# A change to a kernel

A Trainium2 kernel in raw Bass. Each change is traced through the code before it is run; then its result is given, and at the end why.

## The inputs

From the reference program:

~~~python
D_MODEL = 1024
BATCH = 1
SEQ = 512
DEPTH = 1
CHUNK = 64
N_META = 16
Q_BLOCK = 128
EPS = 1e-6
ROPE_THETA = 10000.0
CONV_W = 256
CONV_K = 3
MLA_HEADS = 8
QK_NOPE = 64
QK_ROPE = 32
QK_HEAD = QK_NOPE + QK_ROPE
V_HEAD = 64
MLA_W = MLA_HEADS * V_HEAD
Q_RANK = 256
KV_RANK = 128
RET_HEADS = 4
RET_HEAD = 64
RET_W = RET_HEADS * RET_HEAD
D_MIX = CONV_W + MLA_W + RET_W
IN_SPLITS = (CONV_W, CONV_W, CONV_W, CONV_W, Q_RANK, KV_RANK, QK_ROPE, MLA_W, RET_W, RET_W, RET_W, RET_W)
D_IN = int(np.sum(IN_SPLITS))
IN_OFFSETS = tuple(int(o) for o in np.cumsum(IN_SPLITS)[:-1])
MEM_LEN = 256
GLA_HEADS = 4
GLA_DK = D_MODEL // 8
GLA_DV = D_MODEL // 4
GLA_GATE_RANK = 16
GLA_GATE_TEMP = 16.0
GLA_CHUNK = 64
DSA_HEADS = 8
DSA_KV_HEADS = 2
DSA_HEAD_DIM = 128
IDX_HEADS = 8
IDX_DIM = 64
IDX_TOPK_MAX = 256
MEM_HEADS = 4
MEM_HEAD_DIM = D_MODEL // 4
N_GROUPS = 4
EXPERTS_PER_GROUP = 4
N_EXPERTS = N_GROUPS * EXPERTS_PER_GROUP
EXPERT_TOPK = 2
D_EXPERT = D_MODEL // 4
def setup_inputs(seed=0):
    out = dict(first_inputs(seed))
    for name, value in second_inputs(seed + 1).items():
        if name != "x":
            out[name + "_2"] = value
    return out
def setup_inputs(seed=0):
    import zlib
    import numpy as np
    out = dict(_drawn_inputs(seed))
    spreads = {}
    factors = {'conv_b': 3.946,
     'q_a_norm': 5.877,
     'kv_a_norm': 3.555,
     'q_norm': 8.0,
     'k_norm': 4.273,
     'g_mem_2': 6.32,
     'gla_norm_2': 31.957,
     'dsa_q_norm_2': 28.918,
     'dsa_k_norm_2': 26.239,
     'idx_k_norm_2': 14.692,
     'mem_q_norm_2': 8.0,
     'mem_k_norm_2': 7.805,
     'b_r1_2': 61.921,
     'b_r2_2': 56.877,
     'b_gla_a2_2': 3.387,
     'g_ffn_2': 8.0}
    for name, (base, spread) in spreads.items():
        noise = np.random.default_rng([zlib.crc32(name.encode()), seed]).standard_normal(out[name].shape)
        drawn = base * np.exp(spread * noise) if base else spread * noise
        out[name] = jnp.asarray(drawn.astype(out[name].dtype))
    for name, factor in factors.items():
        out[name] = (out[name] * factor).astype(out[name].dtype)
    return out
~~~

## The kernel

This version passes the check below. Parts that the changes do not touch are left out, as marked.

~~~python
from contextlib import ExitStack
import numpy as np
import concourse.bass as bass
from concourse import mybir
F32 = mybir.dt.float32
F32R = mybir.dt.float32r
ALU = mybir.AluOpType
ACTF = mybir.ActivationFunctionType
X = mybir.AxisListType.X
P = 128
D = 1024
KC = D // P
SEQ = 512
NT = SEQ // P
N_META = 16
L = SEQ + N_META
EPS = 1e-6
CHUNK = 64
QKN, QKR, VH = 64, 32, 64
QKH = QKN + QKR
MLA_H = 8
RET_H, RET_D = 4, 64
MEM = 256
GLA_H, GLA_DV = 4, 256
# ... lines 25 to 28 left out
N_EXP = 16
# ... lines 30 to 55 left out
    def done(self, *keys):
        self.count[self.section] += 1
        for key in keys:
            assert key not in self.at, key
            self.at[key] = (self.section, self.count[self.section])
        return self.sems[self.section], 1
    def after(self, *key):
        section, value = self.known.get(key, (self.section, 1)) if not self.ends else self.known[key]
        return self.sems[section], value
    def end_of(self, section):
        return self.sems[section], self.ends.get(section, 1)
def weight_items(w):
    items = {}
    def add(name, src, cols, chunks=KC, per=2):
        n = sum(b - a for a, b in cols)
        units = []
        for k0 in range(0, chunks, per):
            pieces, at = [], 0
            for a, b in cols:
                pieces.append((at, at + b - a, src[P * k0:P * (k0 + per), a:b].rearrange("(k p) n -> p k n", p=P)))
                at += b - a
            units.append((list(range(k0, k0 + per)), n, pieces))
        items[name] = units
# ... lines 79 to 114 left out
    branch(2, w["w_o_mem_2"])
    for n in range(2):
# ... lines 117 to 122 stand in the diff
SMALL = ("k_rope", "small2")
BY_FEATURE = ("conv_a", "conv_b", "latent", "mla_z", "gla_q", "gla_k", "idx_q")
META_ROW = ("w_ukv0", "w_ukv1")
META_COLS = {"ret_qk": slice(256, 512), "ret_vz": slice(0, 256)}
# ... lines 127 to 152 left out
    order = [("mla_transposes", 0), ("mla_transposes", 1)]
# ... lines 154 to 175 left out
    last = item("w_out1")
# ... lines 177 to 179 left out
    for i, step in enumerate(these):
# ... lines 181 to 185 left out
def make_order():
    order = [("constants",), ("norm", "h")]
# ... lines 188 to 222 left out
    last = [[("part", "w_out21", u, b) for u in range(KC // 2)] for b in range(NT)]
    order += last[0]
    order += [last[1][0], ("r_turn", 0), last[1][1], ("r_stat", 0), ("r_logits", 0)] + last[1][2:]
    order += [last[2][0], ("r_turn", 1), last[2][1], ("r_stat", 1), ("r_logits", 1), ("route", 0)] + last[2][2:] + [("rank", 0)]
    order += [last[3][0], ("r_turn", 2), ("pos", 0), last[3][1], ("r_stat", 2), ("r_logits", 2), ("route", 1)] + last[3][2:]
    order += [("r_turn", 3), ("rank", 1), ("pos", 1), ("r_stat", 3), ("r_logits", 3), ("route", 2), ("rank", 2), ("pos", 2)]
# ... lines 229 to 235 stand in the diff
NORMS = {"h": "ln_w", "h2": "g_mix_2", "mem": "g_mem_2"}
def program(nc, w, out, known):
    order = make_order()
    items = weight_items(w)
    units, first_unit = [], {}
    for step in order:
# ... lines 242 to 244 left out
    x_rows = nc.dram_tensor("x_rows", (N_EXP * E_ROWS, D), F32, kind="Internal").ap()
    mem_keys = nc.dram_tensor("mem_keys", (P, 8 * MEM), F32, kind="Internal").ap()
    mem_vals = nc.dram_tensor("mem_vals", (P, 2 * D), F32, kind="Internal").ap()
    y_rows = nc.dram_tensor("y_rows", (N_EXP * E_ROWS, D), F32, kind="Internal").ap()
    with ExitStack() as ctx:
        base = 16512
        def sb(name, shape, at_kb, dt=F32):
            assert base + at_kb * 1024 + 4 * int(np.prod(shape[1:])) <= nc.sbuf_usable_end, name
            return nc.alloc_sbuf_tensor_at(name, shape, dt, offset=base + round(at_kb * 32) * 32)
        def semaphore(name):
            return ctx.enter_context(nc.semaphore(name))
        ps = ctx.enter_context(nc.psum_tensor("ps", [P, 8, 512], F32))
# ... lines 257 to 264 left out
        x1 = sb("x1", [P, NT, D], 113)
        gains = sb("gains", [P, 64], 129)
        ident = sb("ident", [P, P], 129.25)
# ... lines 268 to 272 left out
        sm = sb("sm", [P, 4, 32], 134)
        SC = 134.5
# ... lines 275 to 378 left out
        xs_over = sb("xs_over", [P, NT, D], 48)
        zeros_over = sb("zeros_over", [P, D], 64)
        xrT = sb("xrT", [P, 2, KC, P], SC + 57.5)
        RS = SC + 65.5
# ... lines 383 to 389 left out
        base16 = sb("base16", [P, 16], RS + 3.0625)
        rank = sb("rank", [P, 4], RS + 3.125)
        r_hot = sb("r_hot", [P, NT, 16], RS + 3.25)
        r_one = sb("r_one", [P, NT, 16], RS + 3.5)
        r_at = sb("r_at", [P, NT, 16], RS + 3.75)
        rt = sb("rt", [P, 16, 16], RS + 4)
        r_e4 = sb("r_e4", [P, NT, 16], RS + 5)
        pos = sb("pos", [P, NT, 2], RS + 5.25, mybir.dt.uint32)
        over = sb("over", [P, 1], RS + 5.3125, mybir.dt.int32)
        count = sb("count", [P, 1], RS + 5.34375)
        share = sb("share", [P, 2, 4], RS + 5.375)
        rs_sq = sb("rs_sq", [P, 4, 4], RS + 5.40625)
        xe = sb("xe", [P, X_BUFS, D], 81)
        xeT = sb("xeT", [P, 2, KC, P], 93)
        ye = sb("ye", [P, 2, D], 101)
# ... lines 405 to 411 stand in the diff
        gla_in = semaphore("gla_in")
        mem_landed = semaphore("mem_landed")
        mem_spilled, mem_back = semaphore("mem_spilled"), semaphore("mem_back")
        route_in = semaphore("route_in")
        gu_in = [semaphore(f"gu_in{i}") for i in range(E_SETS)]
        dn_in = [semaphore(f"dn_in{i}") for i in range(E_SETS)]
        xe_in = [semaphore(f"xe_in{i}") for i in range(X_BUFS)]
        ye_out = [semaphore(f"ye_out{i}") for i in range(2)]
        scattered = semaphore("scattered")
        filled, straight = semaphore("filled"), semaphore("straight")
        over_start, over_filled = semaphore("over_start"), semaphore("over_filled")
# ... lines 423 to 428 stand in the diff
            total[g % RAW_SLOTS] += 16 * len(pieces)
            landed.append(total[g % RAW_SLOTS])
        const_in = semaphore("const_in")
        mask_in = semaphore("mask_in")
        gains_in = [semaphore(f"gains_in{i}") for i in range(2)]
        zeroed = semaphore("zeroed")
        x_in = semaphore("x_in")
        rope_in = semaphore("rope_in")
        decay_in = semaphore("decay_in")
        stored = semaphore("stored")
        LAST = "combined"
        sections = sections_of(order)
        PE = Progress(nc, ctx, "tensor", sections, known)
        ACT = Progress(nc, ctx, "scalar", sections, known)
        DVE = Progress(nc, ctx, "vector", sections, known)
# ... lines 444 to 490 left out
        def expert_rows(rows, e, b=0):
            return rows.rearrange("(r e) d -> e r d", e=N_EXP)[e, P * b:P * b + P, :]
# ... lines 493 to 502 left out
        def load_up(eng, e, s, landed):
            for i, name in enumerate(("w_gate_2", "w_up_2")):
                eng.dma_start(gu[s][:, i, :, :], w[name][0, e].rearrange("(p k) n -> p k n", k=KC)).then_inc(landed, 16)
        def load_down(eng, e, s, landed):
            eng.dma_start(dn[s][:, :, :], w["w_down_2"][0, e].rearrange("(p c) n -> p c n", c=2)).then_inc(landed, 16)
# ... lines 508 to 586 left out
        def _(sp):
# ... lines 588 to 615 left out
            fill_at = range(first_unit["ret_vz"], first_unit["w_out1"] + 4)
            names = {first_unit[name] + u: (name, u) for name in first_unit for u in range(n_units(name))}
            for g, (chunks, n, pieces) in enumerate(units):
# ... lines 619 to 621 left out
                for a, b, src in pieces:
                    sp.dma_start(slot[:, :, a:b], src).then_inc(w_landed[g % RAW_SLOTS], 16)
# ... lines 624 to 631 stand in the diff
                    if names[g] == ("gla_v0", 0):
                        sp.wait_ge(*ACT.after("mkT", KC - 1))
# ... lines 634 to 646 left out
            for e in range(X_BUFS):
                sp.dma_start(xe[:, e, :], expert_rows(x_rows, e)).then_inc(xe_in[e], 16)
# ... lines 649 to 651 left out
            for e in range(N_EXP + 1):
                if e + E_SETS < N_EXP:
                    sp.wait_ge(*PE.after("up", e))
                    load_up(sp, e + E_SETS, e % E_SETS, gu_in[e % E_SETS])
                if e + X_BUFS < N_EXP:
                    sp.wait_ge(*PE.after("xT", e, 1))
                    sp.dma_start(xe[:, e % X_BUFS, :], expert_rows(x_rows, e + X_BUFS)).then_inc(xe_in[e % X_BUFS], 16)
                if e == 0:
                    continue
# ... lines 661 to 672 stand in the diff
            pool.memset(g_rows[:, :], 0.0).then_inc(zeroed, 1)
# ... lines 674 to 678 left out
            def split_low(upto):
                for g in range(fill[0], upto):
# ... lines 681 to 683 left out
                    hi, lo = split_slot(g)
                    pool.tensor_tensor(lo[:, 0:a], raw[:, g % RAW_SLOTS, 0:a], hi[:, 0:a].bitcast(F32),
                                       ALU.subtract).then_inc(*POOL.done(("w_lo", g)))
                fill[0] = max(fill[0], upto)
            def mla_norm_keys(t):
# ... lines 689 to 692 left out
                pool.tensor_tensor(x3, x3, ss[0:rows, 4, at:at + 8].unsqueeze(2).to_broadcast([rows, MLA_H, QKH]),
                                   ALU.mult).then_inc(*POOL.done(("hn1", "k", t)))
                pool.wait_ge(*POOL.after("hn1", "k", t))
                pool.tensor_tensor(x3, x3, qk_gain[0:rows, 1, :].unsqueeze(1).to_broadcast([rows, MLA_H, QKH]),
# ... lines 697 to 703 stand in the diff
                    for i in range(2):
# ... lines 705 to 714 stand in the diff
                        pool.dma_start(expert_rows(x_rows, e, b), zeros_over[:, :]).then_inc(over_filled, 16)
                    pool.wait_ge(over_filled, 16 * len(OVER))
                    for t in range(NT):
                        for i in range(2):
# ... lines 719 to 742 stand in the diff
                elif step == "barrier":
                    barrier(pool, a[0])
                    POOL.section = a[0]
                elif step == "route_start":
                    pool.wait_ge(*PE.after("m_O", NT * MEM_H - 1))
                    pool.memset(all_ones[:, :], float(N_EXP)).then_inc(*POOL.done(("all_ones",)))
# ... lines 749 to 752 left out
                elif step == "pos":
# ... lines 754 to 759 stand in the diff
            readers = {b: [] for b in range(8)}
            def claim(bank, *who):
                for engine, key in readers[bank]:
                    pe.wait_ge(*engine.after(*key))
                readers[bank] = list(who)
# ... lines 765 to 1109 left out
            def mem_values(j):
                h, t = divmod(j, NT)
                pe.wait_ge(*ACT.after("m_PT", j))
                for c in range(2):
# ... lines 1114 to 1116 left out
                    for b in range(2):
                        mm = pe.matmul(ps[:, bank, P * t:P * t + P], mv[:, b, 2 * P * h + P * c:2 * P * h + P * (c + 1)],
                                       m_probT[:, j % 2, P * b:P * b + P], start=(b == 0), stop=(b == 1))
                mm.then_inc(*PE.done(("m_O", j)))
            def r_turn(t):
# ... lines 1122 to 1124 left out
                for k in range(KC):
                    tr = pe.transpose(ps[:, 4 + k // 4, P * (k % 4):P * (k % 4) + P], x1[:, t, P * k:P * k + P], ident[:, :])
                tr.then_inc(*PE.done(("xrT", t)))
            def r_logits(t):
# ... lines 1129 to 1132 left out
                for k in range(KC):
                    mm = pe.matmul(ps[:, 6, 20 * t:20 * t + 20], xrT[:, t % 2, k, :], w_rg[:, k, :], start=(k == 0),
                                   stop=(k == KC - 1), skip_group_check=True)
# ... lines 1136 to 1142 stand in the diff
                    pe.wait_ge(*DVE.after("pos0", i - 1))
                pe.wait_ge(*DVE.after("r_hot", i))
                for t in BLOCKS[i]:
                    for b in range(t + 1):
                        mm = pe.matmul(ps[:, 7, 16 * t:16 * t + 16], (before_t if b == t else all_ones)[:, :], r_hot[:, b, :],
                                       start=(b == 0), stop=(b == t), skip_group_check=True)
                mm.then_inc(*PE.done(("ranked", i)))
                if i == len(BLOCKS) - 1:
                    claim(6, (DVE, ("over",)))
                    for t in range(NT):
                        mm = pe.matmul(ps[:, 6, 80:96], all_ones[:, :], r_hot[:, t, :], start=(t == 0), stop=(t == NT - 1),
                                       skip_group_check=True)
                    mm.then_inc(*PE.done(("counts",)))
            def x_turn(e):
# ... lines 1157 to 1159 left out
                for k in range(KC):
                    tr = pe.transpose(ps[:, k // 4, P * (k % 4):P * (k % 4) + P], xe[:, e % X_BUFS, P * k:P * k + P], ident[:, :])
                    if k % 4 == 3:
                        tr.then_inc(*PE.done(("xT", e, k // 4)))
            def up_product(bank, s, i):
                for k in range(KC):
                    mm = pe.matmul(ps[:, bank, :], xeT[:, i, k, :], gu[s][:, :, k, :], start=(k == 0), stop=(k == KC - 1))
                return mm
            def down_product(s, i):
                for n in range(2):
                    for c in range(2):
                        mm = pe.matmul(ps[:, 5 + n, :], hidT[:, i, P * c:P * c + P], dn[s][:, c, 512 * n:512 * n + 512],
                                       start=(c == 0), stop=(c == 1))
                return mm
            def turned(i):
                for c in range(2):
                    tr = pe.transpose(ps[:, 4, P * c:P * c + P], hid[:, i, P * c:P * c + P], ident[:, :])
                return tr
            def up(e):
# ... lines 1179 to 1182 left out
                up_product(2 + e % 2, e % E_SETS, e % 2).then_inc(*PE.done(("up", e)))
            def turn(e):
                claim(4, (ACT, ("hidT", e)))
                pe.wait_ge(*DVE.after("hid", e))
# ... lines 1187 to 1199 stand in the diff
                            tr = pe.transpose(ps[:, k // 4, P * (k % 4):P * (k % 4) + P], xe[:, 0, P * k:P * k + P], ident[:, :])
# ... lines 1201 to 1211 stand in the diff
                pe.wait_ge(zeroed, 2)
# ... lines 1213 to 1222 left out
            def mix_ret():
                for c in range(4, 6):
                    bank = 6 + c % 2
                    claim(bank, (DVE, ("mix_lo", 2 + c)))
                    for t in range(NT):
                        pe.wait_ge(*DVE.after("y_ret", t))
                        tr = pe.transpose(ps[:, bank, P * t:P * t + P], y_ret[:, t, P * (c - 4):P * (c - 3)], ident[:, :])
                    tr.then_inc(*PE.done(("mixT", 2 + c)))
            pe.wait_ge(const_in, 48)
            for step, *a in order:
# ... lines 1233 to 1301 left out
                elif step == "x_turn":
                    x_turn(*a)
                elif step == "up":
                    up(*a)
                elif step == "turn":
                    turn(*a)
                elif step == "down":
# ... lines 1309 to 1314 stand in the diff
        @block.scalar
        def _(act):
# ... lines 1317 to 1501 left out
            def r_stat(t):
# ... lines 1503 to 1508 left out
                nc.scalar.activation(xs_ffn[:, t, :].rearrange("r (k p) -> r k p", k=KC), x1[:, t, :].rearrange("r (p k) -> r k p", k=KC),
                                     ACTF.Copy, scale=rs_sq[:, 2, t:t + 1]).then_inc(*ACT.done(("xs_ffn", t)))
            def r_weights():
                act.wait_ge(*DVE.after("r_g"))
                nc.scalar.activation(rt[:, 2, :], rt[:, 2, :], ACTF.Exp).then_inc(*ACT.done(("r_eg",)))
                act.wait_ge(*DVE.after("r_d"))
                nc.scalar.activation(rt[:, 9, 0:4], rt[:, 9, 0:4], ACTF.Exp).then_inc(*ACT.done(("r_ed",)))
            def up(e):
                act.wait_ge(*PE.after("up", e))
# ... lines 1518 to 1521 left out
            def turn(e):
                act.wait_ge(*PE.after("turn", e))
# ... lines 1524 to 1538 stand in the diff
                                             scale=rs_sq[:, 2, t:t + 1]).then_inc(over_start, 1)
                    for i in range(len(OVER)):
                        act.wait_ge(over_pe, 4 * i + 2)
                        nc.scalar.activation(e_silu[:, 0, :], ps[:, 2, 0:D_EXP], ACTF.Silu).then_inc(over_act, 1)
                        act.wait_ge(over_pe, 4 * i + 3)
                        nc.scalar.activation(hidT[:, 0, :], ps[:, 4, 0:D_EXP], ACTF.Copy).then_inc(over_act, 1)
                with act.Else():
                    nc.scalar.activation(e_silu[0:1, 0, 0:1], ones[0:1, 0:1], ACTF.Copy).then_inc(straight, 1)
# ... lines 1547 to 1683 left out
            def route_start():
                act.wait_ge(*PE.after("m_O", NT * MEM_H - 1))
                act.dma_start(r_bias[:, 0:4], w["b_r1_2"][0].partition_broadcast(P)).then_inc(route_in, 16)
                act.dma_start(r_bias[:, 4:20], w["b_r2_2"][0].partition_broadcast(P)).then_inc(route_in, 16)
                act.dma_start(w_r[:, :, 0:4], w["w_r1_2"][0].rearrange("(k p) n -> p k n", p=P)).then_inc(route_in, 16)
# ... lines 1689 to 1694 stand in the diff
                act.wait_ge(*PE.after("T", "h", "meta"))
# ... lines 1696 to 1750 left out
            def mix_ret():
                for c in range(4, 6):
                    act.wait_ge(*PE.after("mixT", 2 + c))
                    nc.scalar.activation(mix_hi[:, 2 + c, :], ps[:, 6 + c % 2, :], ACTF.Copy,
                                         scale=col("ret_norm")).then_inc(*ACT.done(("mix_hi", 2 + c)))
            steps = {"mla_sums": mla_sums, "mla_scores": mla_scores, "mla_turn": mla_turn, "ret_start": ret_start,
                     "ret_values": ret_values, "ret_norm": ret_norm, "mix_mla": mix_mla, "mix_ret": mix_ret, "gla_low": gla_low, "gla_decays": gla_decays,
                     "gla_turn": gla_turn, "gla_values": gla_values, "mix": mix, "idx_key": idx_key,
# ... lines 1759 to 1765 stand in the diff
            for step, *a in order:
                if step == "part" and a[0].startswith("gate") and a[1] == a[2] == 0:
# ... lines 1768 to 1772 left out
                    c = D * b + 512 * n
                    act.dma_start(gate_bias[:, n, :], w["b_gate_2"][0, c:c + 512].partition_broadcast(P)).then_inc(bias_in[n], 16)
# ... lines 1775 to 1806 left out
        def _(dve):
# ... lines 1808 to 2135 left out
            def linked(tag):
                step_at = [0]
                def link(ins, *names):
                    step_at[0] += 1
                    ins.then_inc(*DVE.done((tag, step_at[0]), *names))
                    dve.wait_ge(*DVE.after(tag, step_at[0]))
                return link
            def r_start():
# ... lines 2144 to 2150 stand in the diff
            def r_stat(t):
                dve.wait_ge(*ACT.after("r_ss", t))
                mean(("r", t), rs_sq[:, 1, t:t + 1], rs_sq[:, 0, t:t + 1], D)
# ... lines 2154 to 2158 left out
            def route(i):
                ts = BLOCKS[i]
                n, a, b = len(ts), ts[0], ts[-1] + 1
                link = linked(("route", i))
# ... lines 2163 to 2188 left out
            def place(i):
                ts = BLOCKS[i]
                n, a, b = len(ts), ts[0], ts[-1] + 1
                link = linked(("pos", i))
# ... lines 2193 to 2195 left out
                link(dve.tensor_tensor(r_one[:, a:b, :], r_one[:, a:b, :], r_at[:, a:b, :], ALU.mult))
                link(dve.tensor_tensor(r_at[:, a:b, :], r_hot[:, a:b, :], r_at[:, a:b, :], ALU.mult))
                link(dve.tensor_reduce(rt[:, 13, a:b], r_one[:, a:b, :], X, ALU.add))
                link(dve.tensor_reduce(rt[:, 14, a:b], r_at[:, a:b, :], X, ALU.add))
                dve.tensor_copy(pos[:, a:b, 0], rt[:, 13, a:b]).then_inc(*DVE.done(("pos0", i)))
                dve.tensor_tensor(pos[:, a:b, 1], rt[:, 14, a:b], rt[:, 13, a:b], ALU.subtract).then_inc(*DVE.done(*[("pos", t) for t in ts]))
            def r_weights():
                link = linked("shares")
# ... lines 2204 to 2209 stand in the diff
                dve.tensor_tensor(rt[:, 9, 0:4], rt[:, 10, 0:4], rt[:, 5, 0:4], ALU.subtract).then_inc(*DVE.done(("r_d",)))
                dve.wait_ge(*ACT.after("r_eg"))
                link(dve.tensor_reduce(rt[:, 13, 0:4], four[2], X, ALU.add))
                dve.wait_ge(*ACT.after("r_ed"))
                link(dve.tensor_scalar(rt[:, 12, 0:4], rt[:, 9, 0:4], 1.0, None, ALU.add))
# ... lines 2215 to 2220 stand in the diff
            def gated(i, bank):
# ... lines 2222 to 2224 left out
            def x_turn(e):
                for half in range(2):
                    dve.wait_ge(*PE.after("xT", e, half))
                    if e >= 2:
                        dve.wait_ge(*PE.after("up", e - 2))
                    x_turned(e % 2, half).then_inc(*DVE.done(("xeT", e, half)))
            def up(e):
                dve.wait_ge(*ACT.after("e_silu", e))
                if e >= 2:
                    dve.wait_ge(*PE.after("turn", e - 2))
# ... lines 2235 to 2240 stand in the diff
            def overflow():
                register = overflow_flag(dve, "dve")
                with dve.If_ne(register, 0):
                    for i in range(len(OVER)):
                        dve.wait_ge(over_pe, 4 * i + 1)
# ... lines 2246 to 2248 left out
                        gated(0, 2).then_inc(over_dve, 1)
# ... lines 2250 to 2265 stand in the diff
                    dve.wait_ge(*DVE.after("cu", b))
# ... lines 2267 to 2397 left out
            steps = {"top_round": top_round, "norm": norm, "norm_scale": norm_scale, "conv": conv, "latent_sums": latent_sums, "mla_sums": mla_sums,
                     "mla_norm": mla_norm, "mla_scores": mla_scores, "mla_turn": mla_turn, "mla_values": mla_values,
                     "ret_scores": ret_scores, "mla_prob": mla_prob, "ret_norm": ret_norm, "mix_mla": mix_mla, "mix_ret": mix_ret, "gla_decays": gla_decays,
                     "gla_turn": gla_turn, "gla_update": gla_update, "gla_rstd": gla_rstd, "mix": mix, "idx_key": idx_key,
# ... lines 2402 to 2408 stand in the diff
                    dve.wait_ge(*PE.after("gains"))
# ... lines 2410 to 2428 left out
                elif step == "barrier":
# ... lines 2430 to 2436 stand in the diff
        for engine, p in (("tensor", PE), ("scalar", ACT), ("vector", DVE), ("gpsimd", POOL)):
            known[engine] = p.at
            known[engine + " ends"] = p.count
def constants():
    f = np.float32
    pos = np.arange(L, dtype=f)
    def tables(dim):
        inv = f(1.0) / (f(10000.0) ** (np.arange(0, dim, 2, dtype=f) / f(dim)))
# ... lines 2445 to 2453 left out
    cm, sm = tables(QKR)
# ... lines 2455 to 2460 left out
    mm = np.arange(N_META)[:, None]
    decay_m = np.stack([np.exp(g * (c + N_META - mm)) for g in log_g]) * RET_D ** -0.5
    j, i = np.arange(P)[:, None], np.arange(P)[None, :]
    return {
        "c_ident": np.eye(P, dtype=f),
        "c_gla_mask": ((j // CHUNK == i // CHUNK) & (i >= j)).astype(f),
        "c_dsa_mask": np.where(i <= j, 0.0, MASKED).astype(f),
        "c_mla_mask": np.where((np.arange(P)[:, None] < CHUNK) & (np.arange(L)[None, :] >= L - CHUNK), MASKED, 0.0).astype(f),
        "c_rope": rope.astype(f),
# ... lines 2470 to 2475 stand in the diff
def kernel(**inputs):
    import concourse.bacc as bacc
    from concourse.bass_utils import run_bass_kernel_spmd
    arrays = {name: np.ascontiguousarray(a) for name, a in inputs.items()}
# ... lines 2480 to 2492 left out
~~~

## The check

Each version is built for the chip and then run in the instruction-level simulator with its race detector on. The run must end, and the outputs must be finite and agree with the reference within bounds. A version can fail by a data race, a semaphore race, a deadlock, NaN or inf, wrong values, a read of memory that it has not written, or a refusal by the build. The simulator fills memory that was never written with NaN and refuses most reads of bytes that still belong to an earlier tile.

## Change 1, to the kernel above

~~~diff
--- before.py
+++ after.py
@@ -117,6 +117,8 @@
         add(f"w_out2{n}", w["w_out_2"][0], [(512 * n, 512 * n + 512)])
     return items
 E_SETS = 6
+LAST_E = (N_EXP - 2, N_EXP - 1)
+ROW_BANKS = (0, 1, 2, 3, 4, 7, 5, 6)
 E_ROWS = 4 * P
 X_BUFS = 3
 BLOCKS = ((0, 1), (2,), (3,))
@@ -229,7 +231,9 @@
     order += [("r_weights",), ("x_turn", 0)]
     for e in range(N_EXP):
         order += [("up", e)] + [("x_turn", e + 1)] * (e + 1 < N_EXP) + [("down", e - 1)] * (e > 0) + [("turn", e)]
-    order += [("down", N_EXP - 1), ("overflow",), ("combine",)]
+        if e in (2, 5):
+            order += [("last_hot", e // 4)]
+    order += [("overflow",), ("gather",), ("add", 0), ("down", N_EXP - 1), ("add", 1), ("add", 2), ("add", 3), ("last_rows",)]
     return order
 def sections_of(order):
     return ["start"] + [step[1] for step in order if step[0] == "barrier"]
@@ -405,7 +409,17 @@
         hid = sb("hid", [P, 2, D_EXP], 109)
         e_silu = sb("e_silu", [P, 2, D_EXP], 111)
         hidT = sb("hidT", [P, 2, D_EXP], RS + 5.5)
-        yg = sb("yg", [P, 2 * NT, D], 0)
+        yg = sb("yg", [P, 2 * NT, D], SC + 33.5)
+        yl_hi = sb("yl_hi", [P, 2, D], SC, F32R)
+        yl_lo = sb("yl_lo", [P, 2, D], SC + 8, F32R)
+        oh = [sb("oh0", [P, 2, P], 80), sb("oh1", [P, 2, P], SC + 16)]
+        ohT = [sb("ohT0", [P, SEQ], 131.75, F32R), sb("ohT1", [P, SEQ], RS, F32R)]
+        slots = sb("slots", [P, P], 129.75)
+        tl = sb("tl", [P, 24], 133.75)
+        slot_share = sb("slot_share", [P, 2], 133.875)
+        pos_main = sb("pos_main", [P, NT, 2], 133.90625, mybir.dt.uint32)
+        pos_over = sb("pos_over", [P, NT, 2], 133.9375, mybir.dt.uint32)
+        pmf = sb("pmf", [P, 2, 4], 133.96875)
         gu = [sb(f"gu{i}", [P, 2, KC, D_EXP], at) for i, at in enumerate((SC + 33.5, 48, SC + 17.5, 0, 24, SC))]
         dn = [sb(f"dn{i}", [P, 2, D], at) for i, at in enumerate((SC + 49.5, 64, 72, 16, 40, SC + 57.5))]
         bias_in = [semaphore(f"bias_in{i}") for i in range(2)]
@@ -423,6 +437,7 @@
         gathered = [semaphore(f"gathered{t}") for t in range(NT)]
         over_x, over_w, over_y = semaphore("over_x"), semaphore("over_w"), semaphore("over_y")
         over_pe, over_act, over_dve = semaphore("over_pe"), semaphore("over_act"), semaphore("over_dve")
+        over_g, over_added = semaphore("over_g"), semaphore("over_added")
         w_landed = [semaphore(f"w_landed{i}") for i in range(RAW_SLOTS)]
         landed, total = [], [0] * RAW_SLOTS
         for g, (_, _, pieces) in enumerate(units):
@@ -624,8 +639,10 @@
                 if g in fill_at:
                     if g == fill_at[0]:
                         sp.wait_ge(zeroed, 3)
-                    for e in range(N_EXP * (g - fill_at[0]) // len(fill_at), N_EXP * (g - fill_at[0] + 1) // len(fill_at)):
-                        sp.dma_start(x_rows[P * e:P * e + P, :].rearrange("r (a n) -> r a n", n=256),
+                    n_fill = N_EXP + len(LAST_E)
+                    for e in range(n_fill * (g - fill_at[0]) // len(fill_at), n_fill * (g - fill_at[0] + 1) // len(fill_at)):
+                        rows = x_rows[P * e:P * e + P, :] if e < N_EXP else expert_rows(y_rows, LAST_E[e - N_EXP])
+                        sp.dma_start(rows.rearrange("r (a n) -> r a n", n=256),
                                      zeros[:, :].unsqueeze(1).to_broadcast([P, 4, 256])).then_inc(filled, 16)
                 if g in names:
                     first_sets(*names[g])
@@ -661,12 +678,14 @@
                 if e - 1 + E_SETS < N_EXP:
                     sp.wait_ge(*PE.after("down", e - 1))
                     load_down(sp, e - 1 + E_SETS, (e - 1) % E_SETS, dn_in[(e - 1) % E_SETS])
+                if e - 1 in LAST_E:
+                    continue
                 sp.wait_ge(*ACT.after("ye", e - 1))
                 sp.wait_ge(*DVE.after("ye", e - 1))
                 sp.dma_start(expert_rows(y_rows, e - 1), ye[:, (e - 1) % 2, :]).then_inc(ye_out[(e - 1) % 2], 16)
             for t in range(NT):
                 sp.wait_ge(*DVE.after("x", LAST, t))
-                sp.dma_start(out[0, P * t:P * (t + 1), :], x1[:, t, :]).then_inc(stored, 16)
+                sp.dma_start(out[0, P * t:P * (t + 1), :], yg[:, 2 * t, :]).then_inc(stored, 16)
             sp.wait_ge(stored, 16 * NT)
         @block.gpsimd
         def _(pool):
@@ -697,7 +716,7 @@
                                    ALU.mult).then_inc(*POOL.done(("hn2", "k", t)))
             def scatter(ts):
                 if ts[0] == 0:
-                    pool.wait_ge(filled, 16 * N_EXP)
+                    pool.wait_ge(filled, 16 * (N_EXP + len(LAST_E)))
                 for t in ts:
                     pool.wait_ge(*ACT.after("xs_ffn", t))
                     pool.wait_ge(*DVE.after("pos", t))
@@ -705,10 +724,9 @@
                         pool.indirect_dma_start(x_rows, bass.IndirectOffsetOnAxis(ap=pos[:, t, i:i + 1], axis=0),
                                                 xs_ffn[:, t, :], None).then_inc(scattered, 16)
             def overflow():
-                for i in range(2):
-                    pool.wait_ge(ye_out[i], 16 * (N_EXP // 2))
                 register = overflow_flag(pool, "pool")
                 with pool.If_ne(register, 0):
+                    pool.wait_ge(*PE.after("down", N_EXP - 2))
                     pool.memset(zeros_over[:, :], 0.0).then_inc(over_start, 1)
                     pool.wait_ge(over_start, NT + 1)
                     for e, b in OVER:
@@ -719,24 +737,34 @@
                             pool.indirect_dma_start(x_rows, bass.IndirectOffsetOnAxis(ap=pos[:, t, i:i + 1], axis=0),
                                                     xs_over[:, t, :], None).then_inc(over_filled, 16)
                     pool.wait_ge(over_filled, 16 * (len(OVER) + 2 * NT))
+                    for i in range(2):
+                        pool.wait_ge(ye_out[i], 16 * (LAST_E[0] // 2))
                     for i, (e, b) in enumerate(OVER):
                         if i:
                             pool.wait_ge(over_y, 16 * i)
                         pool.dma_start(xe[:, 0, :], expert_rows(x_rows, e, b)).then_inc(over_x, 16)
                         if b == 1:
-                            load_up(pool, e, 0, over_w)
-                            load_down(pool, e, 0, over_w)
+                            load_up(pool, e, 4, over_w)
+                            load_down(pool, e, 4, over_w)
                         pool.wait_ge(over_dve, 3 * i + 3)
                         pool.dma_start(expert_rows(y_rows, e, b), ye[:, 0, :]).then_inc(over_y, 16)
                     pool.wait_ge(over_y, 16 * len(OVER))
-                    gather(y_rows)
+                    for t in range(NT):
+                        if t:
+                            pool.wait_ge(over_added, 2 * t)
+                        for i in range(2):
+                            pool.indirect_dma_start(xs_over[:, i, :], None, y_rows,
+                                                    bass.IndirectOffsetOnAxis(ap=pos_over[:, t, i:i + 1], axis=0)).then_inc(over_g, 16)
                 with pool.Else():
-                    gather(y_rows[0:N_EXP * P, :])
-            def gather(rows):
+                    pool.memset(sm[0:1, 0, 0:1], 0.0).then_inc(straight, 1)
+            def gather():
+                for i in range(2):
+                    pool.wait_ge(ye_out[i], 16 * (LAST_E[0] // 2))
+                pool.wait_ge(*PE.after("down", LAST_E[0] - 2))
                 for t in range(NT):
                     for i in range(2):
-                        pool.indirect_dma_start(yg[:, 2 * t + i, :], None, rows,
-                                                bass.IndirectOffsetOnAxis(ap=pos[:, t, i:i + 1], axis=0)).then_inc(gathered[t], 16)
+                        pool.indirect_dma_start(yg[:, 2 * t + i, :], None, y_rows[0:N_EXP * P, :],
+                                                bass.IndirectOffsetOnAxis(ap=pos_main[:, t, i:i + 1], axis=0)).then_inc(gathered[t], 16)
             for step, *a in order:
                 if step == "mla_norm":
                     mla_norm_keys(a[0])
@@ -754,6 +782,8 @@
                     scatter(BLOCKS[a[0]])
                 elif step == "overflow":
                     overflow()
+                elif step == "gather":
+                    gather()
         n_gain_dmas = len(GAINS) // 2 + 1
         @block.tensor
         def _(pe):
@@ -1136,7 +1166,7 @@
                 mm.then_inc(*PE.done(("rl", t)))
             def rank_rows(i):
                 if i == 0:
-                    pe.wait_ge(route_in, 16 * 7)
+                    pe.wait_ge(route_in, 16 * 8)
                     pe.wait_ge(*POOL.after("all_ones"))
                     claim(7, (DVE, ("pos0", len(BLOCKS) - 1)))
                 else:
@@ -1187,13 +1217,41 @@
                 turned(e % 2).then_inc(*PE.done(("turn", e)))
             def down(e):
                 pe.wait_ge(dn_in[e % E_SETS], 16 * (e // E_SETS + 1))
-                claim(5, (ACT, ("ye", e)))
-                claim(6, (DVE, ("ye", e)))
+                claim(5, *([(DVE, ("yl", e))] if e in LAST_E else [(ACT, ("ye", e))]))
+                claim(6, *([(DVE, ("yl", e))] if e in LAST_E else [(DVE, ("ye", e))]))
                 pe.wait_ge(*ACT.after("hidT", e))
                 down_product(e % E_SETS, e % 2).then_inc(*PE.done(("down", e)))
+            def last_hot(i):
+                pe.wait_ge(*DVE.after("oh", i))
+                claim(7, (DVE, ("slot_share", i)))
+                for t in range(NT):
+                    mm = pe.matmul(ps[:, 7, 0:1], oh[t // 2][:, t % 2, :], tl[:, 8 + 2 * t + i:9 + 2 * t + i], start=(t == 0),
+                                   stop=(t == NT - 1))
+                mm.then_inc(*PE.done(("slot_share", i)))
+                claim(7, (ACT, ("ohT", i)))
+                for t in range(NT):
+                    tr = pe.transpose(ps[:, 7, P * t:P * t + P], oh[t // 2][:, t % 2, :], ident[:, :])
+                tr.then_inc(*PE.done(("ohT", i)))
+            def last_rows():
+                for i in range(2):
+                    pe.wait_ge(*ACT.after("ohT", i))
+                    for t in range(NT):
+                        for n in range(2):
+                            bank = ROW_BANKS[2 * t + n]
+                            if i == 0:
+                                claim(bank)
+                                pe.wait_ge(*DVE.after("yl", LAST_E[0]))
+                            else:
+                                pe.wait_ge(*DVE.after("yl", LAST_E[1]))
+                            cols = slice(512 * n, 512 * n + 512)
+                            pe.matmul(ps[:, bank, :], ohT[i][:, P * t:P * t + P], yl_hi[:, i, cols], start=(i == 0), stop=False)
+                            mm = pe.matmul(ps[:, bank, :], ohT[i][:, P * t:P * t + P], yl_lo[:, i, cols], start=False, stop=(i == 1))
+                            if i == 1:
+                                mm.then_inc(*PE.done(("rows", t, n)))
             def overflow():
                 register = overflow_flag(pe, "pe")
                 with pe.If_ne(register, 0):
+                    pe.wait_ge(*DVE.after("yl", LAST_E[0]))
                     for i, (e, b) in enumerate(OVER):
                         pe.wait_ge(over_x, 16 * (i + 1))
                         for k in range(KC):
@@ -1201,11 +1259,12 @@
                         tr.then_inc(over_pe, 1)
                         pe.wait_ge(over_dve, 3 * i + 1)
                         pe.wait_ge(over_w, 48 * (e + 1))
-                        up_product(2, 0, 0).then_inc(over_pe, 1)
+                        up_product(2, 4, 0).then_inc(over_pe, 1)
                         pe.wait_ge(over_dve, 3 * i + 2)
                         turned(0).then_inc(over_pe, 1)
                         pe.wait_ge(over_act, 2 * i + 2)
-                        down_product(0, 0).then_inc(over_pe, 1)
+                        down_product(4, 0).then_inc(over_pe, 1)
+                    pe.wait_ge(over_added, 2 * NT)
                 with pe.Else():
                     pe.matmul(ps[0:1, 7, 0:1], ones[:, 0:1], ones[:, 0:1], start=True, stop=True).then_inc(straight, 1)
             def latent_sums():
@@ -1309,6 +1368,10 @@
                     down(*a)
                 elif step == "overflow":
                     overflow()
+                elif step == "last_hot":
+                    last_hot(*a)
+                elif step == "last_rows":
+                    last_rows()
                 elif step == "barrier":
                     barrier(pe, a[0])
                     PE.section = a[0]
@@ -1524,15 +1587,25 @@
                 if e >= 2:
                     act.wait_ge(*PE.after("down", e - 2))
                 nc.scalar.activation(hidT[:, e % 2, :], ps[:, 4, 0:D_EXP], ACTF.Copy).then_inc(*ACT.done(("hidT", e)))
+            def last_hot(i):
+                act.wait_ge(*PE.after("ohT", i))
+                nc.scalar.activation(ohT[i][:, :], ps[:, 7, :], ACTF.Copy).then_inc(*ACT.done(("ohT", i)))
             def down(e):
                 act.wait_ge(*PE.after("down", e))
+                if e in LAST_E:
+                    i = LAST_E.index(e)
+                    act.wait_ge(*DVE.after("slot_share", i))
+                    for n in range(2):
+                        nc.scalar.activation(yl_hi[:, i, 512 * n:512 * n + 512], ps[:, 5 + n, :], ACTF.Copy,
+                                             scale=slot_share[:, i:i + 1]).then_inc(*ACT.done(("yl_hi", e, n)))
+                    return
                 if e >= 2:
                     act.wait_ge(ye_out[e % 2], 16 * (e // 2))
                 nc.scalar.activation(ye[:, e % 2, 0:512], ps[:, 5, :], ACTF.Copy).then_inc(*ACT.done(("ye", e)))
             def overflow():
                 register = overflow_flag(act, "act")
                 with act.If_ne(register, 0):
-                    act.wait_ge(*PE.after("down", N_EXP - 1))
+                    act.wait_ge(*PE.after("down", N_EXP - 2))
                     for t in range(NT):
                         nc.scalar.activation(xs_over[:, t, :].rearrange("r (k p) -> r k p", k=KC),
                                              x1[:, t, :].rearrange("r (p k) -> r k p", k=KC), ACTF.Copy,
@@ -1689,6 +1762,7 @@
                 act.dma_start(w_r[:, :, 4:20], w["w_r2_2"][0].rearrange("(k p) n -> p k n", p=P)).then_inc(route_in, 16)
                 act.dma_start(before_t[:, :], w["c_before"]).then_inc(route_in, 16)
                 act.dma_start(base16[:, :], w["c_base"].partition_broadcast(P)).then_inc(route_in, 16)
+                act.dma_start(slots[:, :], w["c_slots"].partition_broadcast(P)).then_inc(route_in, 16)
                 act.dma_start(g8[:, :], w["g_ffn_2"][0].rearrange("(p k) -> p k", k=KC)).then_inc(route_in, 16)
             def mla_sums():
                 act.wait_ge(*PE.after("T", "h", KC - 1))
@@ -1759,7 +1833,7 @@
                      "idx_scores": idx_scores, "dsa_prepare": dsa_prepare, "dsa_scale": dsa_scale, "dsa_scores": dsa_scores,
                      "dsa_turn": dsa_turn, "dsa_values": dsa_values, "mix_dsa": mix_dsa, "mem_prepare": mem_prepare, "mem_scale": mem_scale,
                      "mem_scores": mem_scores, "mem_turn_q": mem_turn_q, "mem_turn": mem_turn, "mem_values": mem_values, "route_start": route_start, "r_turn": r_turn, "r_stat": r_stat,
-                     "r_weights": r_weights, "up": up, "turn": turn, "down": down, "overflow": overflow}
+                     "last_hot": last_hot, "r_weights": r_weights, "up": up, "turn": turn, "down": down, "overflow": overflow}
             tables(LN_EXP)
             act.wait_ge(zeroed, 2)
             load_gains(act, 1)
@@ -2144,7 +2218,7 @@
                 for i in range(4):
                     dve.memset(rank[:, i:i + 1], 4.0 - i).then_inc(*DVE.done(("rank", i)))
                 dve.memset(rs_sq[:, :, :], 1.0).then_inc(*DVE.done(("r_ss0",)))
-                dve.wait_ge(route_in, 16 * 7)
+                dve.wait_ge(route_in, 16 * 8)
                 dve.tensor_tensor(w_rg[:, :, :], w_r[:, :, :], gains[:, GAINS["g_ffn_2"]:GAINS["g_ffn_2"] + KC].unsqueeze(2).to_broadcast([P, KC, 20]),
                                   ALU.mult).then_inc(*DVE.done(("w_rg",)))
                 dve.wait_ge(*DVE.after("w_rg"))
@@ -2204,6 +2278,13 @@
                 dve.wait_ge(*PE.after("counts"))
                 link(dve.tensor_reduce(count[:, :], ps[:, 6, 80:96], X, ALU.max))
                 dve.tensor_scalar(over[:, :], count[:, :], float(P * N_EXP), None, ALU.is_gt).then_inc(*DVE.done(("over",)))
+                link(dve.tensor_tensor(rt[:, 14, 0:4], rt[:, 14, 0:4], rt[:, 13, 0:4], ALU.subtract))
+                link(dve.tensor_scalar(pmf[:, :, :], rt[:, 13:15, 0:4], float(P * N_EXP), None, ALU.is_lt))
+                link(dve.scalar_tensor_tensor(pmf[:, :, :], rt[:, 13:15, 0:4], -float(LAST_E[1]), pmf[:, :, :], ALU.add, ALU.mult))
+                link(dve.tensor_scalar(pmf[:, :, :], pmf[:, :, :], float(LAST_E[1]), None, ALU.add))
+                dve.tensor_copy(pos_main[:, :, :].rearrange("p t i -> p i t"), pmf[:, :, :]).then_inc(*DVE.done(("pos_main",)))
+                link(dve.scalar_tensor_tensor(pos_over[:, :, :].rearrange("p t i -> p i t"), rt[:, 13:15, 0:4], float(LAST_E[1]),
+                                              pmf[:, :, :], ALU.add, ALU.subtract))
                 four = [rt[:, row, :].rearrange("p (t n) -> p t n", n=4) for row in range(16)]
                 dve.tensor_tensor(four[2], rl[:, :, 0:4], rt[:, 0, 0:4].unsqueeze(2).to_broadcast([P, NT, 4]),
                                   ALU.subtract).then_inc(*DVE.done(("r_g",)))
@@ -2215,6 +2296,23 @@
                 link(dve.tensor_tensor(rt[:, 12, 0:4], rt[:, 12, 0:4], rt[:, 13, 0:4], ALU.mult))
                 link(dve.reciprocal(share[:, 0, :], rt[:, 12, 0:4]))
                 link(dve.tensor_tensor(share[:, 1, :], share[:, 0, :], rt[:, 9, 0:4], ALU.mult))
+            def last_hot(i):
+                if i == 0:
+                    link = linked("last")
+                    picks = tl[:, 8:16].rearrange("p (t e) -> p t e", e=2)
+                    link(dve.tensor_tensor(tl[:, 0:4], share[:, 0, :], share[:, 1, :], ALU.subtract))
+                    link(dve.tensor_scalar(picks, r_one[:, :, LAST_E[0]:], 0.0, None, ALU.is_gt))
+                    link(dve.tensor_tensor(picks, picks, tl[:, 0:4].unsqueeze(2).to_broadcast([P, NT, 2]), ALU.mult))
+                    link(dve.tensor_tensor(picks, picks, share[:, 1, :].unsqueeze(2).to_broadcast([P, NT, 2]), ALU.add))
+                    link(dve.tensor_tensor(tl[:, 16:24].rearrange("p (t e) -> p t e", e=2), r_at[:, :, LAST_E[0]:],
+                                           base16[:, LAST_E[0]:].unsqueeze(1).to_broadcast([P, NT, 2]), ALU.subtract))
+                else:
+                    dve.wait_ge(*PE.after("ohT", i - 1))
+                for t in range(NT):
+                    hot = dve.tensor_scalar(oh[t // 2][:, t % 2, :], slots[:, :], tl[:, 16 + 2 * t + i:17 + 2 * t + i], None, ALU.is_equal)
+                hot.then_inc(*DVE.done(("oh", i)))
+                dve.wait_ge(*PE.after("slot_share", i))
+                dve.tensor_copy(slot_share[:, i:i + 1], ps[:, 7, 0:1]).then_inc(*DVE.done(("slot_share", i)))
             def x_turned(i, half):
                 return dve.tensor_tensor(xeT[:, i, 4 * half:4 * half + 4, :], ps[:, half, :].rearrange("p (k n) -> p k n", k=4),
                                          g8[:, 4 * half:4 * half + 4].unsqueeze(2).to_broadcast([P, 4, P]), ALU.mult)
@@ -2235,6 +2333,15 @@
                 gated(e % 2, 2 + e % 2).then_inc(*DVE.done(("hid", e)))
             def down(e):
                 dve.wait_ge(*PE.after("down", e))
+                if e in LAST_E:
+                    i = LAST_E.index(e)
+                    for n in range(2):
+                        cols = slice(512 * n, 512 * n + 512)
+                        dve.wait_ge(*ACT.after("yl_hi", e, n))
+                        lo = dve.scalar_tensor_tensor(yl_lo[:, i, cols], ps[:, 5 + n, :], slot_share[:, i:i + 1],
+                                                      yl_hi[:, i, cols].bitcast(F32), ALU.mult, ALU.subtract)
+                    lo.then_inc(*DVE.done(("yl", e)))
+                    return
                 if e >= 2:
                     dve.wait_ge(ye_out[e % 2], 16 * (e // 2))
                 dve.tensor_copy(ye[:, e % 2, 512:1024], ps[:, 6, :]).then_inc(*DVE.done(("ye", e)))
@@ -2250,16 +2357,29 @@
                         dve.wait_ge(over_pe, 4 * i + 4)
                         dve.tensor_copy(ye[:, 0, 0:512], ps[:, 5, :])
                         dve.tensor_copy(ye[:, 0, 512:1024], ps[:, 6, :]).then_inc(over_dve, 1)
+                    for t in range(NT):
+                        dve.wait_ge(over_g, 32 * (t + 1))
+                        for i in range(2):
+                            dve.scalar_tensor_tensor(x1[:, t, :], xs_over[:, i, :], share[:, i, t:t + 1], x1[:, t, :], ALU.mult,
+                                                     ALU.add).then_inc(over_added, 1)
+                            dve.wait_ge(over_added, 2 * t + i + 1)
                 with dve.Else():
                     dve.memset(count[:, :], 0.0).then_inc(straight, 1)
-            def combine():
+            def add(t):
+                dve.wait_ge(gathered[t], 32)
+                y = yg[:, 2 * t, :]
+                dve.scalar_tensor_tensor(y, y, share[:, 0, t:t + 1], x1[:, t, :], ALU.mult, ALU.add).then_inc(*DVE.done(("x", "first", t)))
+                dve.wait_ge(*DVE.after("x", "first", t))
+                dve.scalar_tensor_tensor(y, yg[:, 2 * t + 1, :], share[:, 1, t:t + 1], y, ALU.mult,
+                                         ALU.add).then_inc(*DVE.done(("x", "second", t)))
+            def last_rows():
                 for t in range(NT):
-                    dve.wait_ge(gathered[t], 32)
-                    dve.scalar_tensor_tensor(x1[:, t, :], yg[:, 2 * t, :], share[:, 0, t:t + 1], x1[:, t, :], ALU.mult,
-                                             ALU.add).then_inc(*DVE.done(("x", "first", t)))
-                    dve.wait_ge(*DVE.after("x", "first", t))
-                    dve.scalar_tensor_tensor(x1[:, t, :], yg[:, 2 * t + 1, :], share[:, 1, t:t + 1], x1[:, t, :], ALU.mult,
-                                             ALU.add).then_inc(*DVE.done(("x", LAST, t)))
+                    dve.wait_ge(*DVE.after("x", "second", t))
+                    for n in range(2):
+                        y = yg[:, 2 * t, 512 * n:512 * n + 512]
+                        dve.wait_ge(*PE.after("rows", t, n))
+                        dve.tensor_tensor(y, ps[:, ROW_BANKS[2 * t + n], :], y,
+                                          ALU.add).then_inc(*DVE.done(*([("x", LAST, t)] if n else [("x", "left", t)])))
             def conv():
                 for b in range(2):
                     y = cy[:, b, :]
@@ -2402,7 +2522,7 @@
                      "idx_scores": idx_scores, "dsa_scale": dsa_scale, "dsa_scores": dsa_scores,
                      "mix_dsa": mix_dsa, "mem_scale": mem_scale, "mem_scores": mem_scores,
                      "mem_values": mem_values, "r_stat": r_stat, "r_logits": r_logits, "route": route, "pos": place, "r_weights": r_weights,
-                     "x_turn": x_turn, "up": up, "down": down, "overflow": overflow, "combine": combine}
+                     "x_turn": x_turn, "up": up, "down": down, "overflow": overflow, "last_hot": last_hot, "add": add, "last_rows": last_rows}
             for step, *a in order:
                 if step == "constants":
                     dve.memset(ss[:, 0:3, 0:NT + 1], 1.0).then_inc(*DVE.done(("ss0", "h")))
@@ -2430,7 +2550,7 @@
                     barrier(dve, a[0])
                     DVE.section = a[0]
                     if a[0] == "dsa":
-                        dve.wait_ge(filled, 16 * N_EXP)
+                        dve.wait_ge(filled, 16 * (N_EXP + len(LAST_E)))
                 elif step == "route_start":
                     dve.wait_ge(*PE.after("m_O", NT * MEM_H - 1))
                     r_start()
@@ -2470,6 +2590,7 @@
         "c_decay": decay.astype(f),
         "c_decay_m": decay_m.astype(f),
         "c_base": np.arange(N_EXP, dtype=f),
+        "c_slots": N_EXP * np.arange(P, dtype=f),
         "c_before": N_EXP * (j < i).astype(f),
         "c_scan": np.tile((np.arange(SEQ) % CHUNK != 0).astype(f), (P, 1)),
     }
~~~

### Trace

1. Hunks in order.
- Constants `LAST_E = (14, 15)` and `ROW_BANKS`. The order gains `last_hot` after experts 2 and 5, then `overflow, gather, add 0, down 15, add 1..3, last_rows`.
- `yg` moves to SC+33.5. New buffers are `yl_hi`, `yl_lo`, `oh`, `ohT`, `slots`, `tl`, `slot_share`, `pos_main`, `pos_over` and `pmf`. New semaphores are `over_g` and `over_added`.
- SP: fills go from 16 to 18, `ye` stores of 14 and 15 are skipped, and `out` is stored from `yg`.
- Pool: overflow uses set 4 and `pos_over`, and a separate `gather` uses `pos_main`.
- PE, ACT, DVE: `last_hot`, the split of experts 14/15 in banks 5/6, and `last_rows` over 8 banks. `route_in` rises to 8 and `c_slots` is added.

2. Address map, in KB with SC = 134.5 and RS = 200. `yg` is 8 x 4 = 32, so 168 to 200. It lies over gu0 (168 to 184), dn0 (184 to 192) and dn5 (192 to 200). Set 0 serves experts 0, 6, 12 and set 5 serves 5, 11. `gather` waits `PE.after("down", LAST_E[0] - 2)`, which is down 12. PE matmuls complete in program order, so up 12 and down 11 are finished too. SP loads no later expert into sets 0 or 5 (12+6 and 11+6 exceed 15). This overlay is ordered.

3. `yl_hi` 134.5 to 142.5 and `yl_lo` to 150.5 lie over gu5, last read by up 11; the writers wait for down 14. `oh1` is 150.5 to 151.5, between gu5 and gu2 (152). `oh0` is 80 to 81, between dn2 and `xe`. `ohT0` is 131.75 to 133.75, `tl` ends by 133.85, `slot_share` at 133.875, and `pos_main`, `pos_over`, `pmf` end exactly at 134.0 where `sm` begins. The names at lines 268 to 272 and 383 to 389, which may share 129.75 to 131.75 and the 200 to 202 of `ohT1`, are left out; `g8` is among what cannot be placed. No printed line shows a live clash.

4. Fill. For 18 fills, the integer ranges `n_fill * k // len` cover 0..17 once. Items 16 and 17 zero block 0 of experts 14 and 15 in `y_rows`. Pool and DVE both wait 16*18. Since `filled` is then complete, the wait is exact.

5. Route constants: two bias loads, two `w_r` loads, `before_t`, `base16`, `slots`, `g8` make 8. DVE and PE both wait 128. `slots` holds 16*p, landed before its first read.

6. Positions. Does `rt[:, 13:15, 0:4]` still hold every block? `place` writes columns 0:2, 2:3, 3:4, and `r_weights` reads them before `rt[:, 13]` is reduced again. Left-out `route` lines could touch rows 13/14, but nothing printed does. Row 14 is first+second, and the first new link subtracts row 13. The mask is pos < 2048, and `pmf` = (pos-15)*mask+15: pos=37 gives 37, pos=2100 gives 15. `pos_over` = pos+15-pmf: 15 for the former, 2100 for the latter. Row 15 is slot 0 of expert 15, a zero row. Each dependent write is linked by a wait; `pos_main` reaches Pool through the later DVE work behind down 12.

7. Shares. `r_at` after `place` is e+16*rank where routed, else 0. Minus `base16`: rank 3 of expert 14 gives 48, which equals `slots[3]`; an unrouted token gives -14, matching nothing. `picks` is (s0-s1)*first+s1, right for both choices. `oh` is [token, slot], so the product with `tl` gives a share per slot, zero for empty slots. Rank 128 or more matches none and belongs to overflow.

8. `last_hot` handshakes. i=0: DVE makes `oh`, PE waits it, claims bank 7 and produces; DVE copies `slot_share`; the second claim waits that copy; transposes follow, ACT copies. i=1: DVE waits `ohT` 0 before overwriting `oh`, and the PE claim waits ACT's `ohT` 0. No cycle appears, and bank 7 never has two engines at once.

9. Down 14 and 15. Could ACT and DVE collide on banks 5/6? ACT reads 5 then 6; DVE waits `yl_hi` n=0 before 5 and n=1 before 6. While DVE reads 5, ACT can only be on 6. The claims name only `yl`, but `yl` follows both ACT reads. DVE takes one PSUM tensor plus one SBUF tensor, which is legal. hi and lo are written as F32R and every matmul pairs F32R with F32R.

10. `ye_out`: experts 0,2..12 use index 0, seven stores; 1,3..13 use index 1, seven stores. The waits of 16*(14//2)=112 match both final values. Old experts keep their own e//2 counts.

11. `add`: `gathered[t]` reaches 32 after two DMAs. add 0 runs before down 15 on DVE; does that lock? Pool needs only down 12 and the stores, all earlier than down 15. The `gathered` chain ends. The second add waits the first.

12. `last_rows`. Tile 0 uses banks 0,1; tile 1 2,3; tile 2 4,7; tile 3 5,6. i=0 starts each bank once, after claims, including `yl` 15 for 5/6. i=1 adds two products without start. The middle tile t=2 adds banks 4 and 7 into `yg[:, 4]`. DVE waits each `rows` key, and the SP store waits the second half. The `ohT` lhsT is [slot, token], so the output is by token.

13. Overflow branch. down 14 comes after up 15 and x_turn 15, so `xe` 0, gu1, dn1 and set 4 are free. Live expert 15 data sits in `hidT` index 1 and set 3 (0 to 24), untouched by the branch's index 0. PE waits `yl` 14 before banks 5/6. `over_g` 32(t+1) and `over_added` 2t guard the two `xs_over` slots, and the final PE wait of 8 protects the banks from `last_rows`. `x1` is updated on DVE before `add` with waits.

14. In the straight branch Pool writes one word of `sm` and bumps `straight`; no printed wait reads that semaphore. PE's dummy matmul in bank 7 follows ACT's `ohT` 1 read through ACT's later `hidT` work and PE's waits on it.

15. Weighing: every printed dependency closes. The riskiest new access is the gather into `yg` over gu0/dn0/dn5, closed by `pool.wait_ge(*PE.after("down", LAST_E[0] - 2))`. The residual risk is the unseen layout under `ohT` and `slots`. The forecast is that the version passes.

Verdict before the run: it passes the check (chance of passing: 79 in 100).

### Result

The version passed the check. It also gave the right result on a Trainium2 chip.

## Why change 1 passed

A near version read memory that it had not written, or went out of bounds:

~~~text
RuntimeError: Attempt to read data for sbuf tensor dn1_213 (id: 170) accessed memory that's potentially conflicting with
  - zeros_over_166 (line 257, 
~~~

From that version to this one:

~~~diff
--- before.py
+++ after.py
@@ -757,5 +757,5 @@
                                                     bass.IndirectOffsetOnAxis(ap=pos_over[:, t, i:i + 1], axis=0)).then_inc(over_g, 16)
                 with pool.Else():
-                    pool.memset(zeros_over[0:1, 0:1], 0.0).then_inc(straight, 1)
+                    pool.memset(sm[0:1, 0, 0:1], 0.0).then_inc(straight, 1)
             def gather():
                 for i in range(2):
~~~

The place that broke in the near version was the Pool `Else` branch. `dn1` starts at 64 KB and spans 8 KB. `zeros_over` is also at 64 KB and spans 4 KB, so it covers half of `dn1`, the down weights of experts 1, 7 and 13.

The change removes Pool's two waits `pool.wait_ge(ye_out[i], 16 * (N_EXP // 2))`, which stood before the flag. Pool may now reach the branch while experts still run. The `If_ne` side gets `pool.wait_ge(*PE.after("down", N_EXP - 2))` before its `zeros_over` memset, and down 14 follows down 13. The `Else` side gets no such wait, so its one-word write must land outside the weight sets.

`pool.memset(sm[0:1, 0, 0:1], 0.0)` does that. `sm` occupies 134 to 134.5 KB, between the end of `pmf` and the start of `yl_hi`.

The near version wrote `zeros_over[0:1, 0:1]` there, and its message names a read of `dn1` against `zeros_over`. The differing line is the writer: it is the only line that differs, and the other memset of `zeros_over` sits behind down 14. The rule that most reads must not meet bytes that still belong to another tensor comes from the check, and the message shows it for `dn1`; the overlap comes from the code.

The trace in hindsight. The forecast was right, but the deciding risk was only brushed. Step 14 says "Pool writes one word of `sm`". It never notes that this branch lost the `ye_out` waits, or why the word must lie outside `dn1`. Step 13 does cover the guarded side: it calls `dn1` free once down 14 is done, which holds because down 13, the last reader of `dn1`, comes before down 14. Step 15 ranks the gather over gu0/dn0/dn5 as riskiest; the near run points at the `Else` memset instead.

Recounted and correct: `yg` 168 to 200, the 112 of `ye_out`, 18 fills, 8 route loads, `over_added` 8.

Steps 3 and 6 rested on left-out lines: the layout around `ohT` and `slots`, and rows 13 and 14 of `rt`. The pass settles these doubts for the simulated run, and the correct chip result supports it. The overflow branch on inputs that overflow is not shown as run.

To carry over. When a change removes waits that stood before a runtime branch, check both sides of the branch, even a one-word dummy write: compare its address with every buffer laid over it and still in use at the earliest moment the engine can now arrive.
